# A change to a kernel

A Trainium2 kernel in raw Bass. Each change is traced through the code before it is run; then its result is given, and at the end why.

## The inputs

From the reference program:

~~~python
D_MODEL = 2048
BATCH = 1
SEQ = 256
DEPTH = 1
N_META = 16
HEAD_DIM = 64
ATTN_WIDTH = D_MODEL // 2
N_HEADS = ATTN_WIDTH // HEAD_DIM
N_KV_HEADS = N_HEADS // 4
KV_GROUP = N_HEADS // N_KV_HEADS
KV_WIDTH = N_KV_HEADS * HEAD_DIM
SSM_WIDTH = D_MODEL - ATTN_WIDTH
SSM_GROUP_CH = 16
SSM_GROUPS = SSM_WIDTH // SSM_GROUP_CH
SSM_STATE = 64
WINDOW = 128
BLOCK = 128
PAD = BLOCK - N_META
D_FF = 4 * D_MODEL
IN_WIDTH = ATTN_WIDTH + 2 * KV_WIDTH + SSM_WIDTH
NORM_EPS = 1e-6
NEG_INF = -1e30
STEP_MIN = 1e-3
STEP_MAX = 1e-1
_first_inputs = first_inputs
_narrow_inputs = first_inputs
GRID_W = 64
CTX_LEN = 256
BRANCH_WIDTH = 1024
N_BRANCH = 3
HY_WIDTH = BRANCH_WIDTH
HY_ORDER = 2
HY_CONV = 3
HY_EMB = 33
HY_BANDS = (HY_EMB - 1) // 2
HY_FILTER_HIDDEN = 64
HY_DECAY_TARGET = 1e-2
HY_FAST_DECAY = 0.3
HY_SLOW_DECAY = 1.5
HG_HEADS = 8
HG_DK = 128
HG_DV = BRANCH_WIDTH // HG_HEADS
HG_FWIDTH = HG_HEADS * HG_DK
HG_WIDTH = HG_HEADS * HG_DV
HG_F_MIN = 1e-30
DN_QK_HEADS = 4
def setup_inputs(seed=0):
    out = dict(first_inputs(seed))
    for name, value in second_inputs(seed + 1).items():
        if name != "x":
            out[name + "_2"] = value
    return out
def setup_inputs(seed=0):
    import zlib
    import numpy as np
    out = dict(_drawn_inputs(seed))
    spreads = {}
    factors = {'ssm_lambda_re': 200.0,
     'c_ctx_2': 2.767,
     'ssm_lambda_im': 28.672,
     'ssm_log_step': 29.92,
     'ssm_b_re': 38.952,
     'ssm_b_im': 39.184,
     'ssm_c_re': 39.288,
     'ssm_c_im': 38.672}
    for name, (base, spread) in spreads.items():
        noise = np.random.default_rng([zlib.crc32(name.encode()), seed]).standard_normal(out[name].shape)
        drawn = base * np.exp(spread * noise) if base else spread * noise
        out[name] = __import__('jax').numpy.asarray(drawn.astype(out[name].dtype))
    for name, factor in factors.items():
        out[name] = (out[name] * factor).astype(out[name].dtype)
    return out
~~~

## The kernel

This version passes the check below. Parts that the changes do not touch are left out, as marked.

~~~python
import numpy as np
import concourse.bass as bass
from concourse import mybir
from concourse.alu_op_type import AluOpType as ALU
F32 = mybir.dt.float32
I32 = mybir.dt.int32
U32 = mybir.dt.uint32
F32R = mybir.dt.float32r
ACT = mybir.ActivationFunctionType
AX = mybir.AxisListType
P = 128
DM = 2048
KD = DM // P
NMETA = 16
T = 256
L = T + NMETA
# ... lines 17 to 25 left out
READS = (4, 1, 0, 3, 2, 5, 6, 7, 8, 9, 10)
ADA_ROWS = 12
PI_PARTS = (6.28125, 1.9350051879882812e-3, 3.0199159819e-7)
def layout_params(i):
    def col(v):
        return np.ascontiguousarray(np.asarray(v).reshape(-1, P).T)
    def every(v):
        v = np.asarray(v).reshape(1, -1)
        return np.broadcast_to(v, (P, v.shape[1]))
# ... lines 35 to 68 left out
    offsets, at = {}, 0
# ... lines 70 to 102 left out
        half = P >> (level + 1)
# ... lines 104 to 109 left out
    offsets, at = {}, 0
# ... lines 111 to 134 left out
class Signals:
    def __init__(self, nc, known):
        self.nc, self.known, self.sems, self.value, self.marks = nc, known, {}, {}, {}
# ... lines 138 to 142 left out
    def made(self, name, *what):
        sem = self.sem(name)
        self.value[name] += 1
        if what:
            assert what not in self.marks, what
            self.marks[what] = (name, self.value[name])
        return sem, 1
# ... lines 150 to 156 left out
    def at(self, *what):
        if not self.known:
            return self.sem("vector_done"), 1
        name, value = self.known[what]
        return self.sem(name), value
    def now(self, name):
        return self.sem(name), self.value[name]
    def mark(self, name, *what):
        self.marks[what] = (name, self.value[name])
class Space:
    def __init__(self, tensor, size, at=0):
        self.tensor, self.size, self.at = tensor, size, at
# ... lines 169 to 187 left out
def every(strand):
    for _ in strand:
        pass
def beside(strand, shares, background):
    if isinstance(shares, int):
        shares = [0] + [1] * shares
    total, whole = sum(n for _, n in background), sum(shares)
    gens = [g for g, _ in background]
    due = given = 0
    for share in shares:
        due += share
        while gens and given < total * due / whole:
            try:
                next(gens[0])
                given += 1
            except StopIteration:
                gens.pop(0)
        next(strand, None)
    every(strand)
    for g in gens:
        every(g)
class Group:
    def __init__(self, name, index, w, kchunks, col, tokens, evacuate, high=None, low=None, ready=None, whole=None):
        self.name, self.index, self.kchunks, self.col, self.tokens = name, index, kchunks, col, tokens
        self.w, self.evacuate = w, evacuate
        self.high, self.low, self.ready, self.x, self.split = high, low, ready, whole, high is not None
        self.ring = []
class Kernel:
    SLOTS, COLS, HALVES = 8, 512, 5
    def __init__(self, nc, io, known, pofs, cofs):
        self.nc, self.io, self.pofs, self.cofs = nc, io, pofs, cofs
        self.s = Signals(nc, known)
        self.s.sem("vector_done")
        sb = lambda name, *shape, dt=F32: nc.alloc_sbuf_tensor(name, [P, *shape], dt)
        self.ring = sb("weights_ring", self.SLOTS, self.COLS)
        with nc.sbuf_tensor("second_cos", [P, 8, L], F32) as self.cs2, nc.sbuf_tensor("between_cos", [P, 384], F32), \
                nc.sbuf_tensor("second_sin", [P, 8, L], F32) as self.sn2:
            pass
        self.whi, self.wlo = (sb(n, self.HALVES, self.COLS, dt=F32R) for n in ("weights_hi", "weights_lo"))
        self.acc = [nc.alloc_psum_tensor(f"acc{m}", [P, 512], F32) for m in range(4)]
        self.bank = [nc.alloc_psum_tensor(f"bank{b}", [P, 512], F32) for b in range(4)]
        self.params = sb("params_sb", max(b for a, b in pofs.values()))
        self.consts = sb("consts_sb", max(b for a, b in cofs.values()))
        self.res = sb("residual", KD, L)
# ... lines 232 to 237 stand in the diff
        self.cc, self.cc_sig = sb("cc", 32), sb("cc_sig", 32)
        self.mods_row = sb("mods_row", 512)
        self.ab = sb("ab", 4, 32)
        self.whole = sb("whole_i32", 64, dt=I32)[:, :]
        sb("between", 48)
# ... lines 243 to 249 stand in the diff
        self.ident = self.c("ident")
        self.places()
        self.plan()
# ... lines 253 to 258 left out
    def space(self, at=0):
        return Space(self.arena, ARENA, at)
    def halves_space(self, at=0):
        return Space(self.arena_r, ARENA, at)
    def places(self):
        xin = Space(self.xin[:, :, :].rearrange("p a b -> p (a b)"), KD * 512)
# ... lines 265 to 270 left out
        xin.at = 12 * 512
# ... lines 272 to 341 left out
        self.hz, self.mats = a.take(2, 3072), a.take(4, 2 * T)
        self.hs, self.hd, self.kr, self.ki = (a.take(2, 1024) for _ in range(4))
# ... lines 344 to 347 left out
        self.gates, self.mtmp = a.take(8, T), a.take(4, T)
        self.branch_r = self.halves_space(a.at).take(24, 512)
    def plan(self):
        io, self.groups, order = self.io, {}, []
# ... lines 352 to 361 left out
        def gates(n, **x):
            add("gates", n, io["w_in2"][:, 11296:], n, KD, T, store_gates, **x)
        def feed_forward(up, down, evacuate):
            for half in range(2):
                for n in range(8 * half, 8 * half + 8):
                    add(up, n, io[up], n, KD, T, squared_relu, **moving(T))
                for n in range(4):
                    add(down, 4 * half + n, io[down][4096 * half:4096 * half + 4096, :], n, 32, T, evacuate,
                        high=lambda kc: self.hid[:, kc, 0:T], low=lambda kc: self.hid[:, kc, T:],
                        ready=lambda kc, half=half: ("hidden", up, 32 * half + kc))
        for n in range(5):
            add("w_in", n, io["w_in"], n, KD, L, keep_projection, **x1)
        for n in range(ADA_ROWS):
            add("w_ada", n, io["w_ada"], n, KD, 0, None)
        for n in range(2):
            add("w_glu", n, io["w_glu"], n, 8, T, keep_gate, **moving(T))
        for n in range(4):
            add("w_out", n, io["w_out"], n, KD, T, add_to_residual, **moving(T))
        feed_forward("w_up", "w_down", add_to_residual)
        for n in range(9):
            add("w_in2a", n, io["w_in2"][:, 0:4608], n, KD, 2 * T, store_state, **x2(2 * T))
        for n in READS:
            read(n, **x2(T))
# ... lines 385 to 392 stand in the diff
                    high=lambda kc, b=b: self.branch_r[:, 8 * b + kc, 0:T], low=lambda kc, b=b: self.branch_r[:, 8 * b + kc, T:])
        for n in range(4):
            add("w_out2", n, io["w_out2"], n, KD, T, gated_residual, **moving(T))
        feed_forward("w_ff1", "w_ff2", gated_residual)
        columns = []
        for n in range(ADA_ROWS, 24):
            g = Group("w_ada", n, io["w_ada"].rearrange("(c p) n -> p c n", p=P), KD, n, 0, None)
            self.groups["w_ada", n] = g
            columns += [(g, kc) for kc in range(KD)]
        self.loads, self.columns_after = [], {}
        hosts = [(g, kc) for g in order if g.name == "w_in2a" and g.index for kc in range(KD)]
        due = 0
        for i, (g, kc) in enumerate(hosts):
# ... lines 406 to 413 left out
        for n, (g, kc) in enumerate(self.loads):
# ... lines 415 to 436 left out
    def some(self, name, *numbers):
        return [self.groups[name, n] for n in numbers]
# ... lines 439 to 442 left out
def barrier(k, me, name):
    eng = {"tensor": k.nc.tensor, "vector": k.nc.vector, "scalar": k.nc.scalar}[me]
    k.s.mark(me + "_done", "end", name, me)
    for other in ("tensor", "vector", "scalar"):
        eng.wait_ge(*k.s.at("end", name, other))
def serial(k, ins, *what):
    ins.then_inc(*k.s.made("vector_done", *what))
    k.nc.vector.wait_ge(*k.s.now("vector_done"))
class Own:
    def __init__(self, k):
        self.k, self.last = k, None
    def __call__(self, ins, *what):
        ins.then_inc(*self.k.s.made("vector_done", *what))
        self.last = self.k.s.now("vector_done")
def weights_sync(k):
    sp, s = k.nc.sync, k.s
    for n, (g, kc) in enumerate(k.loads):
# ... lines 460 to 466 left out
def split_scalar(k, groups, prepare={}):
    a, s = k.nc.scalar, k.s
    for i, g in enumerate(groups):
        for kc in range(g.kchunks):
            n, whi, wlo = halves(k, g, kc)
            if i in prepare:
                prepare[i](k, g, kc)
            a.wait_ge(*s.at("weights", g.ring[kc]))
# ... lines 475 to 482 stand in the diff
    v, s = k.nc.vector, k.s
    for i, g in enumerate(groups):
        for kc in range(g.kchunks):
            n, whi, wlo = halves(k, g, kc)
            if i in prepare:
                prepare[i](k, g, kc)
# ... lines 489 to 496 stand in the diff
        evacuate_vector(k, groups[-1], m)
def split_tensor(k, groups, between={}):
    pe, s = k.nc.tensor, k.s
    for g in groups:
        for name, index in g.before:
            pe.wait_ge(*s.at("drained", name, index))
        for kc in range(g.kchunks):
            if (g.name, g.index, kc) in between:
                between[g.name, g.index, kc]()
            n, whi, wlo = halves(k, g, kc)
            xhi, xlo = g.high(kc), g.low(kc)
            if g.ready and g.col == 0:
                pe.wait_ge(*s.at(*g.ready(kc)))
            pe.wait_ge(*s.at("low", n))
            for m in range(4):
                cols = slice(m * P, (m + 1) * P)
                first, last = kc == 0 and (not g.shared or m % 2 == 0), kc == g.kchunks - 1
                pe.matmul(g.out[m], wlo[:, cols], xhi, start=first, stop=False, skip_group_check=g.shared)
                pe.matmul(g.out[m], whi[:, cols], xlo, start=False, stop=False, skip_group_check=g.shared)
                mm = pe.matmul(g.out[m], whi[:, cols], xhi, start=False, stop=last, skip_group_check=g.shared)
                if last:
                    mm.then_inc(*s.made("tensor_done", "summed", g.name, g.index, m))
                elif m == 3:
                    mm.then_inc(*s.made("tensor_done", "halves_used", n))
            if last:
                s.mark("tensor_done", "halves_used", n)
def operand_scalar(tag, src):
    def prepare(k, g, kc):
        a, s = k.nc.scalar, k.s
        a.wait_ge(*s.at("operand", tag, kc))
        a.activation(g.high(kc), src(kc), ACT.Copy).then_inc(*s.made("scalar_done", "operand_high", tag, kc))
    return prepare
def operand_vector(tag, src, make):
    def prepare(k, g, kc):
        v, s = k.nc.vector, k.s
        for c in ((0, 1) if kc == 0 else (kc + 1,)):
            if c < g.kchunks:
                make(k, c)
                s.mark("vector_done", "operand", tag, c)
        v.wait_ge(*s.at("operand_high", tag, kc))
        v.tensor_tensor(g.low(kc), src(kc), g.high(kc).bitcast(F32), ALU.subtract).then_inc(*s.made("vector_done"))
    return prepare
def made_already(k, c):
    pass
def whole_tensor(k, g):
    pe, s = k.nc.tensor, k.s
    for name, index in g.before:
        pe.wait_ge(*s.at("drained", name, index))
    for kc in range(g.kchunks):
        pe.wait_ge(*s.at("weights", g.ring[kc]))
        for m in range(4):
            last = kc == g.kchunks - 1
# ... lines 549 to 556 left out
        if last:
            s.mark("tensor_done", "ring_free", g.ring[kc])
    for m in range(4):
        yield
def whole_scalar(k, g):
    for _ in range(2 * g.kchunks):
        yield
    for m in range(4):
        g.evacuate(k, g, m)
# ... lines 566 to 578 stand in the diff
    elif g.name == "w_out" and m == 4:
        part = slice(4 * g.index, 4 * g.index + 4)
        k.nc.scalar.wait_ge(*k.s.at("residual", "w_out", 4 * g.index + 3))
        k.nc.scalar.activation(k.mix[:, part, :], k.res[:, part, NMETA:], ACT.Square).then_inc(
            *k.s.made("scalar_done", "squares", "rms2", g.index))
def copy(k, out, src):
    return k.nc.vector.tensor_scalar(out, src, 1.0, None, ALU.mult, ALU.bypass)
def drained(k, g, m):
    if m == 3:
        k.s.mark("vector_done", "drained", g.name, g.index)
def keep_projection(k, g, m):
    if m < 4:
        k.nc.vector.wait_ge(*k.s.at(*summed(g, m)))
        copy(k, k.pj[:, 4 * g.col + m, :], g.out[m]).then_inc(*k.s.made("vector_done"))
# ... lines 593 to 597 left out
        k.nc.vector.tensor_tensor(k.gl[:, c, :], k.gl[:, c, :], k.gate[:, c, :], ALU.mult).then_inc(*k.s.made("vector_done", "glu", c))
def gate_scalar(k, g, m):
    a, s, c = k.nc.scalar, k.s, 4 * g.col + m
    if m < 4:
        a.wait_ge(*s.at(*summed(g, m)))
        a.activation(k.gate[:, c, :], g.out[m], ACT.Sigmoid, bias=k.p("b_glu")[:, c:c + 1]).then_inc(*s.made("scalar_done", "glu_gate", c))
        if m == 3:
            s.mark("scalar_done", "drained", g.name, g.index)
# ... lines 606 to 610 left out
def add_to_residual(k, g, m):
    dst = k.res[:, 4 * g.col + m % 4, NMETA:]
    if m < 4:
        k.nc.vector.wait_ge(*k.s.at(*summed(g, m)))
        k.nc.vector.tensor_tensor(dst, dst, g.out[m], ALU.add).then_inc(*k.s.made("vector_done", "residual", g.name, 4 * g.index + m))
        drained(k, g, m)
def gated_residual(k, g, m):
    c, gate = 4 * g.col + m % 4, 32 if g.name == "w_out2" else 80
    dst = k.res[:, c, NMETA:]
    if m < 4:
        k.nc.vector.wait_ge(*k.s.at(*summed(g, m)))
        k.nc.vector.scalar_tensor_tensor(dst, g.out[m], k.mods[:, gate + c, 0:1], dst, ALU.mult, ALU.add).then_inc(
            *k.s.made("vector_done", "residual", g.name, 4 * g.index + m))
        drained(k, g, m)
def squared_relu(k, g, m):
# ... lines 626 to 632 left out
    if m < 4:
        tmp = k.relu[:, m, :]
        v.wait_ge(*s.at(*summed(g, m)))
        v.tensor_scalar(tmp, g.out[m], 0.0, None, ALU.max, ALU.bypass).then_inc(*s.made("vector_done", "relu", g.name, g.index, m))
        drained(k, g, m)
        v.wait_ge(*s.now("vector_done"))
        v.tensor_tensor(k.relu_sq[:, m, :], tmp, tmp, ALU.mult).then_inc(*s.made("vector_done", "relu_sq", g.name, g.index, m))
# ... lines 640 to 644 left out
def stored(k, g, m, tile, func, dst, what):
# ... lines 646 to 649 left out
    if s.value.get("stored%d" % m):
        a.wait_ge(*s.now("stored%d" % m))
    a.activation(tile, g.out[m], func).then_inc(*s.made("scalar_done"))
    if m == 3:
        s.mark("scalar_done", "drained", g.name, g.index)
    a.wait_ge(*s.now("scalar_done"))
    a.dma_start(dst.rearrange("(c p) t -> p c t", p=P)[:, 4 * g.col + m, :], tile).then_inc(
        *s.landed("stored%d" % m, what, 4 * g.col + m))
def store_state(k, g, m):
    stored(k, g, m, k.stage_a[:, m % 4, :], ACT.Copy, k.io["s_state"], "state")
def store_read(k, g, m):
    stored(k, g, m, k.stage_b[:, m % 4, :], ACT.Copy, k.io["s_read"], "read")
def store_gates(k, g, m):
    stored(k, g, m, (k.stage_b if g.index < 6 else k.stage_c)[:, m % 4, :], ACT.Sigmoid, k.io["s_gate"], "gate")
def merge_branch(k, g, m):
# ... lines 665 to 670 left out
    v.tensor_tensor(tmp, g.out[m], k.gates[:, c % 8, :], ALU.mult).then_inc(*s.made("vector_done", "gate_used", b, c))
# ... lines 672 to 674 left out
        v.tensor_tensor(k.mix[:, c, :], k.mix[:, c, :], tmp, ALU.add).then_inc(*s.made("vector_done"))
# ... lines 676 to 705 left out
    v.tensor_scalar(rs, k.bank[0][:, 0:n], 1.0 / (chunks * P), 1e-6, ALU.mult, ALU.add).then_inc(*s.made("vector_done", "mean", tag))
# ... lines 707 to 727 left out
def modulation_column(k, g, kc):
# ... lines 729 to 733 left out
    else:
        v.wait_ge(*s.at("column", g.index, kc - 1))
        ins = v.scalar_tensor_tensor(acc, k.slot(g.ring[kc]), part, acc, ALU.mult, ALU.add)
# ... lines 737 to 775 left out
    for _ in range(8):
# ... lines 777 to 782 left out
    for dst in range(2):
# ... lines 784 to 787 left out
    for _ in range(8):
# ... lines 789 to 808 left out
    for _ in range(10):
        yield
def heads_vector(k):
    v, s = k.nc.vector, k.s
    for n, (kt, c) in enumerate((kt, c) for kt in range(3) for c in range(2)):
        k0, kn = KEYS[kt]
        dst = k.vt1[0:kn, kt, 2 * P * c:2 * P * (c + 1)].rearrange("p (a b d) -> p a b d", a=2, b=2)
# ... lines 816 to 845 left out
    for n, kv, qt, half, chunk, head in attention_units(k, b):
# ... lines 847 to 859 left out
        for _ in range(3):
# ... lines 861 to 871 left out
    for n, kv, qt, half, chunk, head in attention_units(k, b):
# ... lines 873 to 888 left out
        for _ in range(5):
# ... lines 890 to 893 left out
    for n, kv, qt, half, chunk, head in attention_units(k, b):
# ... lines 895 to 924 left out
    for _ in range(5):
        yield
def states_tensor(k):
    for _ in range(8):
# ... lines 929 to 967 left out
    v.tensor_copy(k.p1[0:64, :], t0[0:64, :]).then_inc(*s.made("vector_done"))
    v.tensor_scalar(k.p1[64:, :], t1[64:, :], -1.0, None, ALU.mult, ALU.bypass).then_inc(*s.made("vector_done"))
    v.tensor_scalar(k.p2[0:64, :], t1[0:64, :], -1.0, None, ALU.mult, ALU.bypass).then_inc(*s.made("vector_done"))
# ... lines 971 to 975 left out
    v.tensor_tensor(k.l1, k.cr, p1b, ALU.mult).then_inc(*s.made("vector_done"))
    serial(k, v.tensor_tensor(k.tc, k.ci, p2b, ALU.mult))
    v.tensor_tensor(k.l1, k.l1, k.tc, ALU.add).then_inc(*s.made("vector_done"))
# ... lines 979 to 989 left out
    for _ in range(5):
# ... lines 991 to 1072 left out
    for _ in range(13):
# ... lines 1074 to 1077 left out
    for name, index in g.before:
        pe.wait_ge(*s.at("drained", name, index))
    for kc in range(g.kchunks):
# ... lines 1081 to 1088 left out
    for _ in range(17):
# ... lines 1090 to 1098 left out
    for _ in range(17):
        yield
def every_other_channel(channels, k, parity):
    for _ in range(8 * parity):
# ... lines 1103 to 1105 left out
def mixers1(k, me, heads, states, attention, channels, modulation):
    groups = [(modulation(k, k.groups["w_ada", n]), 17) for n in range(ADA_ROWS)]
# ... lines 1108 to 1124 left out
        v.tensor_tensor(part, part, y, ALU.mult).then_inc(*s.made("vector_done", "gelu_in", q))
# ... lines 1126 to 1151 left out
    if kc in (1, 2):
# ... lines 1153 to 1179 left out
    k.nc.vector.tensor_tensor(k.gl[:, c, :], k.mix[:, 8 + c, :], k.t3[:, c, :], ALU.mult).then_inc(*k.s.made("vector_done"))
# ... lines 1181 to 1237 left out
class Paced:
    def __init__(self, strand, ahead=0):
        self.strand, self.given, self.ahead = strand, 0, ahead
    def __call__(self, k, g, kc):
        step = KD * READS.index(g.index) + kc
        while self.given < (step + self.ahead - 5) * 50 / 164:
            next(self.strand, None)
            self.given += 1
# ... lines 1246 to 1256 left out
        for kc in range(KD):
# ... lines 1258 to 1337 left out
def conv_vector(k, dst, src, w, rows, bias=None):
# ... lines 1339 to 1365 left out
        v.tensor_tensor(y, y, z, ALU.mult).then_inc(*s.made("vector_done", "silu", n))
        if feat:
            v.wait_ge(*s.now("vector_done"))
            v.tensor_tensor(z, y, y, ALU.mult).then_inc(*s.made("vector_done", "len_sq", n))
# ... lines 1370 to 1372 left out
            v.tensor_scalar(z, k.bank[b][:, 0:tokens], 1.0, 1e-6, ALU.mult, ALU.add).then_inc(*s.made("vector_done", "len_mean", n))
# ... lines 1374 to 1387 left out
            v.tensor_copy(tm, k.bank[2 + b][:, :]).then_inc(*s.made("vector_done", "tokens", n))
# ... lines 1389 to 1393 left out
    for _ in range(6):
# ... lines 1395 to 1397 left out
    for _ in range(2):
# ... lines 1399 to 1407 left out
    for _ in range(6):
# ... lines 1409 to 1445 left out
    v.tensor_scalar(gl, gl, -1.0, None, ALU.mult, ALU.bypass).then_inc(*s.made("vector_done", "gl"))
# ... lines 1447 to 1449 left out
    v.tensor_copy(k.gsum, k.bank[2][:, 0:64].rearrange("p (j c) -> p j c", j=4)).then_inc(*s.made("vector_done"))
    v.wait_ge(*s.at("column_sums"))
    serial(k, v.tensor_tensor(k.mods[:, 4 * ADA_ROWS:, 0], k.bank[2][:, P:P + 96 - 4 * ADA_ROWS], k.p("b_ada")[:, 4 * ADA_ROWS:], ALU.add))
    v.tensor_scalar(k.mods[:, 64:80, 0], k.mods[:, 64:80, 0], 1.0, None, ALU.add, ALU.bypass).then_inc(*s.made("vector_done"))
# ... lines 1454 to 1468 left out
def keys_and_queries(k, r, head, half):
    keys, queries = k.hg[r]["k_at"], k.hq_at + 2 * P * (head % 2)
    first, second = (keys, queries + half) if r == 0 else (queries, keys + half)
# ... lines 1472 to 1478 left out
    h, after, before, end = hg_views(k, r)
    ev = lambda name, *x: ("hg_" + name, r, head, *x)
    for _ in range(13):
# ... lines 1482 to 1517 left out
    h, after, before, end = hg_views(k, r)
# ... lines 1519 to 1573 left out
        half = P >> (level + 1)
# ... lines 1575 to 1600 left out
def forget_scalar(k, r, head):
    a, s = k.nc.scalar, k.s
    h, after, before, end = hg_views(k, r)
# ... lines 1604 to 1608 left out
    for _ in range(7):
# ... lines 1610 to 1631 left out
    for level in range(7):
        yield
        a.wait_ge(*s.at(*ev("spans", level)))
        _, m0, m1 = half_columns(h["lev"], P >> (level + 1))
# ... lines 1636 to 1641 left out
    for _ in range(6):
# ... lines 1643 to 1725 left out
    half = P >> (level + 1)
# ... lines 1727 to 1747 left out
def delta_vector(k, r, head):
# ... lines 1749 to 1752 left out
    hd = head + 8 * r
# ... lines 1754 to 1795 left out
    for level in range(5, -1, -1):
# ... lines 1797 to 1802 left out
        if level:
            some = level_columns(flat(x), level, r)
            own(v.tensor_tensor(some, some, compact(b0, level), ALU.subtract))
        some = level_columns(flat(xt), level, 1 - r)
# ... lines 1807 to 1893 left out
    for _ in range(12):
# ... lines 1895 to 1910 left out
    v.tensor_tensor(q, q, k.hsg, ALU.mult).then_inc(*s.made("vector_done", "hg_q", head))
# ... lines 1912 to 1919 left out
    for _ in range(36):
# ... lines 1921 to 1930 left out
    v.tensor_tensor(z, z, k.dsg, ALU.mult).then_inc(*s.made("vector_done", "dn_gate", head))
# ... lines 1932 to 1934 left out
    bank, sq = (k.acc[3], k.hsq) if name == "hg" else (k.bank[1], k.dsq)
# ... lines 1936 to 1939 left out
def end_vector(k, name, head):
    v, s = k.nc.vector, k.s
    if name == "hg":
        o, sq, w, gate, dst = k.ho, k.hsq, k.p("hg_norm_w"), flat(k.hgt[head % 2]), k.branch[1][:, head, :]
        halves, bank = k.acc[2:4], k.acc[3]
    else:
        o, sq, w, gate, dst = k.do, k.dsq, k.p("dn_norm_w"), k.dzg[head % 2], k.branch[2][:, head, :]
        halves, bank = [k.bank[0], k.bank[2]], k.bank[1]
# ... lines 1948 to 1951 left out
    v.tensor_tensor(sq, o, o, ALU.mult).then_inc(*s.made("vector_done", name + "_o_sq", head))
    yield
    v.wait_ge(*s.at(name + "_o_sum", head))
    v.tensor_scalar(sq, bank[:, 0:T], 1.0 / P, 1e-6, ALU.mult, ALU.add).then_inc(*s.made("vector_done", name + "_o_mean", head))
# ... lines 1956 to 1959 left out
    v.tensor_tensor(dst, o, gate, ALU.mult).then_inc(*s.made("vector_done", name + "_end", head))
# ... lines 1961 to 1966 left out
def chain(k, name, start, strand, end, delay=0):
    for _ in range(delay):
        yield
    for head in range(8):
        before = [end(k, name, head - 1)] if head else []
        phases = 0
        for _ in lockstep(before + [strand(k, r, head) for r in range(2)] + [start(k, head)]):
# ... lines 1974 to 1981 left out
def heads2_tensor(k):
    heads2(k, hg_start_tensor, forget_tensor, dn_start_tensor, delta_tensor, end_tensor, whole_tensor)
    barrier(k, "tensor", "heads2")
def heads2_vector(k):
# ... lines 1986 to 2003 left out
    barrier(k, "vector", "heads2")
def nothing(k, g):
    for _ in range(2 * g.kchunks + 4):
        yield
def heads2_scalar(k):
# ... lines 2009 to 2020 left out
    barrier(k, "scalar", "heads2")
# ... lines 2022 to 2029 left out
def hyena_row(k, n):
    a, s, io = k.nc.scalar, k.s, k.io
    if n:
        hyena_taps(k, n)
    a.dma_start(k.row[0:1, :], io["hy_skip"][n:n + 1, :]).then_inc(*s.landed("hy_row", "hy_row", n))
# ... lines 2035 to 2037 left out
def hyena_scalar(k):
    a, s, io = k.nc.scalar, k.s, k.io
    feats, w1, w2, h64, r64 = filter_views(k)
    for m in range(4):
        a.wait_ge(*s.at("gate", 20 + m))
    for c in range(7):
        hyena_raw(k, c)
    a.dma_start(k.mats, io["dft"]).then_inc(*s.landed("hy_in"))
    a.dma_start(k.win, io["window"]).then_inc(*s.landed("hy_in"))
    a.dma_start(feats, io["feats"]).then_inc(*s.landed("hy_in"))
    a.dma_start(w1, io["hy_w1"]).then_inc(*s.landed("hy_in"))
    a.dma_start(w2, io["hy_w2"]).then_inc(*s.landed("hy_in", "hy_in"))
    hyena_taps(k, 0)
# ... lines 2051 to 2065 stand in the diff
        yield
def hyena_tensor(k):
    pe, s = k.nc.tensor, k.s
    feats, w1, w2, h64, r64 = filter_views(k)
    for c in range(24):
        if c >= 4:
            pe.wait_ge(*s.at("hy_z", c - 4))
        pe.wait_ge(*s.at("hy_conv", c))
        for j in range(2):
            mm = pe.transpose(k.bank[c % 4][:, P * j:P * j + P], k.hy_y[c % 8][:, P * j:P * j + P], k.ident)
        mm.then_inc(*s.made("tensor_done", "hy_t", c))
        yield
    pe.wait_ge(*s.at("hy_in"))
    pe.wait_ge(*s.at("hy_z", 23))
    for n, (lhs, rhs) in enumerate(((w1, feats), (w2, h64))):
        if n:
            pe.wait_ge(*s.at("hy_sin", 0))
        pe.matmul(k.bank[0][0:64, 0:T], lhs, rhs, start=True, stop=True).then_inc(*s.made("tensor_done", "hy_hidden", n))
        yield
    barrier(k, "tensor", "hy_filter")
    for n in range(2):
        yield from convolve_tensor(k, n)
        barrier(k, "tensor", "hyena%d" % n)
    for c in range(8):
        if c >= 4:
            pe.wait_ge(*s.at("hy_out", c - 4))
        for j in range(2):
            mm = pe.transpose(k.bank[c % 4][:, P * j:P * j + P], k.hz[:, j, P * c:P * c + P], k.ident)
        mm.then_inc(*s.made("tensor_done", "hy_out_t", c))
        yield
def hyena_vector(k):
    v, s, z = k.nc.vector, k.s, k.hz
    feats, w1, w2, h64, r64 = filter_views(k)
    taps = k.p("hy_conv_w").rearrange("p (j c) -> p j c", j=3)
    for c in range(24):
        v.wait_ge(*s.at("hy_raw", c))
        if c >= 8:
# ... lines 2103 to 2113 stand in the diff
        serial(k, v.tensor_scalar(r64, h64, 1.0 / (2 * np.pi), MAGIC, ALU.mult, ALU.add))
        serial(k, v.tensor_scalar(r64, r64, -MAGIC, None, ALU.add, ALU.bypass))
        for part in PI_PARTS:
            serial(k, v.scalar_tensor_tensor(h64, r64, -part, h64, ALU.mult, ALU.add))
        v.tensor_scalar(h64, h64, 3.1415925, -3.1415925, ALU.min, ALU.max).then_inc(*s.made("vector_done", "hy_reduced", n))
        yield
    barrier(k, "vector", "hy_filter")
    for n in range(2):
        yield from convolve_vector(k, n)
        barrier(k, "vector", "hyena%d" % n)
    for c in range(8):
        v.wait_ge(*s.at("hy_out_t", c))
# ... lines 2126 to 2135 stand in the diff
    return buf[:, j, 512 * half:512 * half + 512]
def transform_tensor(k, n, name, mat, src):
    pe, s = k.nc.tensor, k.s
    for m in range(2):
        for half in range(2):
            pe.wait_ge(*s.at("hy_bank", n, name, 2 * m + half))
            for j in range(2):
# ... lines 2143 to 2157 stand in the diff
    pe.wait_ge(*s.at("hy_row", n))
    for m in range(2):
# ... lines 2160 to 2170 left out
    for half in range(2):
        pe.wait_ge(*s.at("hy_bank", n, "last", half))
        for j in range(2):
            mm = pe.matmul(k.bank[half][0:1, :], fwd_im[:, j, 0:1], half_of(k.hs, j, half), start=j == 0, stop=j == 1)
        mm.then_inc(*s.made("tensor_done", "hy_last", n, half))
# ... lines 2176 to 2179 left out
    pe.wait_ge(*s.at("hy_spectrum", n))
# ... lines 2181 to 2187 left out
def convolve_vector(k, n):
    v, s, z = k.nc.vector, k.s, k.hz
    hs, hd, kr, ki, win, row = k.hs, k.hd, k.kr, k.ki, k.win, k.row[0:1, :]
    v.wait_ge(*s.at("hy_row", n))
    for m in range(2):
        for half in range(2):
            sl, tmp = slice(512 * half, 512 * half + 512), kr[:, 0, 512 * half:512 * half + 512]
# ... lines 2195 to 2199 left out
            v.tensor_tensor(hs[:, m, sl], bf[:, :], tmp, ALU.add).then_inc(*s.made("vector_done"))
            serial(k, v.tensor_tensor(hd[:, m, sl], bf[:, :], tmp, ALU.subtract), "hy_taps", n, m, half)
            yield
    serial(k, v.tensor_tensor(hs, hs, win, ALU.mult))
    v.tensor_tensor(hd, hd, win, ALU.mult).then_inc(*s.made("vector_done"))
# ... lines 2205 to 2221 stand in the diff
    serial(k, v.tensor_tensor(ki, ur, ki, ALU.mult))
    serial(k, v.tensor_tensor(ui, ui, kr, ALU.mult))
    serial(k, v.tensor_tensor(ur, ur, kr, ALU.mult))
    serial(k, v.tensor_tensor(ur, ur, tmp, ALU.subtract))
    serial(k, v.tensor_tensor(ui, ui, ki, ALU.add))
    v.tensor_copy(ui[0:1, 0, :], row).then_inc(*s.made("vector_done", "hy_spectrum", n))
    yield
    for m in range(2):
        for half in range(2):
            gate = z[:, m, 1024 * (n + 1) + 512 * half:1024 * (n + 1) + 512 * half + 512]
# ... lines 2232 to 2245 stand in the diff
    a, s = k.nc.scalar, k.s
    b, c = divmod(n, 16)
    if n >= 8:
        a.wait_ge(*s.at("gate_used", (n - 8) // 16, (n - 8) % 16))
    a.dma_start(k.gates[:, c % 8, :], chunk_of(k, "s_gate", n)).then_inc(*s.landed("gate_in%d" % (c % 8), "gate_in", b, c))
def branch_scalar(b):
    def prepare(k, g, kc):
        a, s = k.nc.scalar, k.s
        if g.index % 4 == 0:
            a.activation(g.high(kc), k.branch[b][:, kc, :], ACT.Copy).then_inc(*s.made("scalar_done", "operand_high", "branch%d" % b, kc))
# ... lines 2256 to 2260 left out
def merge_scalar(k):
# ... lines 2262 to 2267 left out
    barrier(k, "scalar", "merge")
def merge_tensor(k):
    split_tensor(k, merge_groups(k))
    barrier(k, "tensor", "merge")
def merge_vector(k):
    split_vector(k, merge_groups(k), {4 * b: operand_vector("branch%d" % b, lambda kc, b=b: k.branch[b][:, kc, :], made_already)
                                      for b in range(3)})
    barrier(k, "vector", "merge")
# ... lines 2276 to 2287 left out
def layernorm_vector(k, tag, x, gain):
# ... lines 2289 to 2295 left out
    v.wait_ge(*s.at("sum", tag))
# ... lines 2297 to 2302 left out
def modulate_and_scale(k, x, c):
    k.nc.vector.wait_ge(*k.s.at("normed", "ln1", c))
    modulate(k, x, k.mix, c, 48, 64, 0)
    k.nc.vector.wait_ge(*k.s.now("vector_done"))
    k.nc.vector.tensor_scalar(x[:, c, :], x[:, c, :], ALPHA, None, ALU.mult, ALU.bypass).then_inc(*k.s.made("vector_done"))
def output2_tensor(k):
    x = k.res[:, :, NMETA:]
    split_tensor(k, k.some("w_out2", *range(4)))
    barrier(k, "tensor", "w_out2")
    layernorm_tensor(k, "ln1", x, k.mix)
    split_tensor(k, k.feed_forward("w_ff1", "w_ff2"))
    barrier(k, "tensor", "w_ff2")
    layernorm_tensor(k, "ln2", x, k.mix)
def output2_scalar(k):
    a, s, x = k.nc.scalar, k.s, k.res[:, :, NMETA:]
    split_scalar(k, k.some("w_out2", *range(4)), {0: operand_scalar("w_out2", lambda kc: k.mix[:, kc, :])})
    barrier(k, "scalar", "w_out2")
    layernorm_scalar(k, "ln1", x, k.mix[:, :, :], k.p("ln1_b"))
    split_scalar(k, k.feed_forward("w_ff1", "w_ff2"), {0: operand_scalar("w_ff1", lambda kc: k.mix[:, kc, :])})
    barrier(k, "scalar", "w_ff2")
    layernorm_scalar(k, "ln2", x, k.mix[:, :, :], k.p("ln2_b"))
def output2_vector(k):
    v, s, x = k.nc.vector, k.s, k.res[:, :, NMETA:]
    serial(k, v.tensor_scalar(x, x, ALPHA, None, ALU.mult, ALU.bypass))
    split_vector(k, k.some("w_out2", *range(4)), {0: operand_vector("w_out2", lambda kc: k.mix[:, kc, :], made_already)})
    barrier(k, "vector", "w_out2")
    layernorm_vector(k, "ln1", x, k.p("ln1_g"))
    make = lambda k, c: modulate_and_scale(k, x, c)
    split_vector(k, k.feed_forward("w_ff1", "w_ff2"), {0: operand_vector("w_ff1", lambda kc: k.mix[:, kc, :], make)})
    barrier(k, "vector", "w_ff2")
    layernorm_vector(k, "ln2", x, k.p("ln2_g"))
def tensor_program(k):
    project1_tensor(k)
    mixers1_tensor(k)
# ... lines 2337 to 2343 stand in the diff
    project1_vector(k)
    mixers1_vector(k)
# ... lines 2346 to 2352 stand in the diff
    project1_scalar(k)
    mixers1_scalar(k)
# ... lines 2355 to 2361 stand in the diff
    sp, s = k.nc.sync, k.s
    weights_sync(k)
# ... lines 2364 to 2367 left out
    sp.wait_ge(*s.now("out"))
# ... lines 2369 to 2376 left out
def kernel(**inputs):
# ... lines 2378 to 2399 left out
    def built(known):
        nc = bacc.Bacc("TRN2", target_bir_lowering=False, num_devices=1, dynamic_dma_scratch_size=2048)
        io = {k: nc.dram_tensor("in_" + k, v.shape, F32, kind="ExternalInput").ap() for k, v in arrays.items()}
        io |= {k: nc.dram_tensor("out_" + k, s, F32, kind="ExternalOutput").ap() for k, s in outs.items()}
        io |= {k: nc.dram_tensor(k, s, F32, kind="Internal").ap() for k, s in scratch.items()}
        return nc, program(nc, io, known, pofs, cofs)
    _, known = built({})
# ... lines 2407 to 2410 left out
~~~

## The check

Each version is built for the chip and then run in the instruction-level simulator with its race detector on. The run must end, and the outputs must be finite and agree with the reference within bounds. A version can fail by a data race, a semaphore race, a deadlock, NaN or inf, wrong values, a read of memory that it has not written, or a refusal by the build. The simulator fills memory that was never written with NaN and refuses most reads of bytes that still belong to an earlier tile. The race detector takes semaphore waits and drains, with what follows from them, as order. Queue order serves between TensorE's matmuls and transposes, except in the row-tile case below; on another engine it does not order a compute instruction's write after an earlier compute instruction's read, whatever the distance. It also counts as data races, when nothing orders them, two engines on one PSUM bank and 32-partition quadrant, reads included; two matmuls from different row tiles of one tiling mode into one bank and quadrant; and two Pool instructions in which different Q7 cores both read or both write the same 16 partitions, the cores being counted from each operand's start partition. A wait on an engine's compute instruction covers its earlier compute instructions. Most reads of SBUF or PSUM bytes last written under another tensor's name are refused, padding included.

## Change 1, to the kernel above

~~~diff
--- before.py
+++ after.py
@@ -232,6 +232,8 @@
         with nc.sbuf_tensor("moving_halves", [P, KD, 512], F32R) as self.xin_r:
             pass
         self.xin = sb("moving", KD, 512)
+        with nc.sbuf_tensor("mixed_halves", [P, 16, T], F32R) as mix_r:
+            pass
         self.mix = sb("mixed", 16, T)
         self.rstd = sb("rstd", L)
         self.mods = sb("mods", 96, 2)
@@ -243,7 +245,10 @@
         with nc.sbuf_tensor("arena_halves", [P, ARENA], F32R) as self.arena_r:
             pass
         self.arena = sb("arena", ARENA)
+        with nc.sbuf_tensor("level_halves", [P, 14, T], F32R) as level_r:
+            pass
         self.level_own = sb("level_masks", 7, 512)
+        self.x3_hi = [mix_r[:, kc, :] if kc < 12 else level_r[:, kc - 12, :] for kc in range(KD)]
         masks = self.c("masks").rearrange("p (r l t) -> p r l t", r=2, l=7)
         self.masks = [masks[:, r] for r in range(2)]
         self.upto = [self.c("upto")[:, P * r:P * r + P] for r in range(2)]
@@ -385,8 +390,10 @@
         whole = dict(whole=lambda kc: self.xin[:, kc, 0:T])
         for n in range(11, 13):
             read(n, **whole)
-        for n in range(12):
+        for n in range(6):
             gates(n, **whole)
+        for n in range(6, 12):
+            gates(n, high=lambda kc: self.x3_hi[kc], low=lambda kc: self.xin_r[:, kc, 0:T])
         for b in range(3):
             for n in range(4):
                 add("w_branch", 4 * b + n, io["w_branch%d" % b], n, 8, T, merge_branch,
@@ -475,8 +482,8 @@
             if n >= k.HALVES:
                 a.wait_ge(*s.at("halves_used", n - k.HALVES))
             a.activation(whi, k.slot(g.ring[kc]), ACT.Copy).then_inc(*s.made("scalar_done", "high", n))
-            if i and 2 <= kc < 7:
-                evacuate_scalar(k, groups[i - 1], kc - 2)
+            if i and kc - behind(groups[i - 1]) in range(5):
+                evacuate_scalar(k, groups[i - 1], kc - behind(groups[i - 1]))
     for m in range(5):
         evacuate_scalar(k, groups[-1], m)
 def split_vector(k, groups, prepare={}, after={}):
@@ -489,8 +496,8 @@
             v.wait_ge(*s.at("high", n))
             v.tensor_tensor(wlo, k.slot(g.ring[kc]), whi.bitcast(F32), ALU.subtract).then_inc(*s.made("vector_done", "low", n))
             s.mark("vector_done", "ring_free", g.ring[kc])
-            if i and 2 <= kc < 7:
-                evacuate_vector(k, groups[i - 1], kc - 2)
+            if i and kc - behind(groups[i - 1]) in range(5):
+                evacuate_vector(k, groups[i - 1], kc - behind(groups[i - 1]))
             for column, c in after.get((g.index, kc), ()) if g.name == "w_in2a" else ():
                 modulation_column(k, column, c)
     for m in range(5):
@@ -566,13 +573,15 @@
         yield
 def summed(g, m):
     return "summed", g.name, g.index, m | 1 if g.shared else m
+def behind(g):
+    return 7 if g.evacuate is store_gates else 2
 def evacuate_vector(k, g, m):
-    if g.evacuate not in (store_state, store_read):
+    if g.evacuate not in (store_state, store_read, store_gates):
         g.evacuate(k, g, m)
 def evacuate_scalar(k, g, m):
     if g.evacuate is squared_relu:
         square_high(k, g, m)
-    elif g.evacuate in (store_state, store_read):
+    elif g.evacuate in (store_state, store_read, store_gates):
         g.evacuate(k, g, m)
     elif g.evacuate is keep_gate:
         gate_scalar(k, g, m)
@@ -2051,15 +2060,23 @@
     for c in range(24):
         if c < 17:
             hyena_raw(k, c + 7)
-        yield
+        if c >= 2:
+            hyena_kept(k, c - 2)
+        yield
+    hyena_kept(k, 22)
+    hyena_kept(k, 23)
     for n in range(2):
         a.wait_ge(*s.at("hy_reduced", n))
         a.activation(h64, h64, ACT.Sin).then_inc(*s.made("scalar_done", "hy_sin", n))
         yield
     barrier(k, "scalar", "hy_filter")
+    hyena_row(k, 0)
     for n in range(2):
-        hyena_row(k, n)
-        for _ in range(27):
+        yield from convolve_scalar(k, n)
+        if n == 0:
+            a.wait_ge(*s.at("hy_spectrum", n))
+            hyena_row(k, 1)
+        for _ in range(4):
             yield
         barrier(k, "scalar", "hyena%d" % n)
     for _ in range(8):
@@ -2103,11 +2120,7 @@
             v.wait_ge(*s.at("hy_t", c - 8))
         conv_vector(k, k.hy_y[c % 8], k.hy_raw[c % 8], lambda j: taps[:, j, c:c + 1], 4, k.p("hy_conv_b")[:, c:c + 1])
         s.mark("vector_done", "hy_conv", c)
-        if c >= 2:
-            hyena_kept(k, c - 2)
-        yield
-    hyena_kept(k, 22)
-    hyena_kept(k, 23)
+        yield
     for n, bias in enumerate(("hy_b1", "hy_b2")):
         v.wait_ge(*s.at("hy_hidden", n))
         serial(k, v.tensor_scalar(h64, k.bank[0][0:64, 0:T], k.p(bias)[0:64, :], None, ALU.add, ALU.bypass))
@@ -2126,10 +2139,10 @@
         v.tensor_copy(k.branch[0][:, c, :], k.bank[c % 4][:, 0:T]).then_inc(*s.made("vector_done", "hy_out", c))
         yield
 def hyena_kept(k, c):
-    v, s = k.nc.vector, k.s
-    v.wait_ge(*s.at("hy_t", c))
-    copy(k, k.hz[:, :, P * c:P * c + P], k.bank[c % 4][:, 0:T].rearrange("p (j t) -> p j t", j=2)).then_inc(
-        *s.made("vector_done", "hy_z", c))
+    a, s = k.nc.scalar, k.s
+    a.wait_ge(*s.at("hy_t", c))
+    a.activation(k.hz[:, :, P * c:P * c + P], k.bank[c % 4][:, 0:T].rearrange("p (j t) -> p j t", j=2), ACT.Copy).then_inc(
+        *s.made("scalar_done", "hy_z", c))
 def matrices(k):
     return [k.mats[:, i, :].rearrange("p (a b) -> p a b", a=2) for i in range(4)]
 def half_of(buf, j, half):
@@ -2143,15 +2156,30 @@
                 mm = pe.matmul(k.bank[2 * m + half][:, :], mat[:, j, P * m:P * m + P], half_of(src, j, half), start=j == 0, stop=j == 1)
             mm.then_inc(*s.made("tensor_done", "hy_" + name, n, m, half))
             yield
-def transform_vector(k, n, name, dst, following):
-    v, s = k.nc.vector, k.s
+def transform_scalar(k, n, name, dst, following):
+    a, s = k.nc.scalar, k.s
     for m in range(2):
         for half in range(2):
-            v.wait_ge(*s.at("hy_" + name, n, m, half))
-            v.tensor_copy(half_of(dst, m, half), k.bank[2 * m + half][:, :]).then_inc(*s.made("vector_done"))
+            a.wait_ge(*s.at("hy_" + name, n, m, half))
+            a.activation(half_of(dst, m, half), k.bank[2 * m + half][:, :], ACT.Copy).then_inc(*s.made("scalar_done"))
             for f in following:
-                s.mark("vector_done", "hy_bank", n, f, 2 * m + half)
-            yield
+                s.mark("scalar_done", "hy_bank", n, f, 2 * m + half)
+            yield
+def convolve_scalar(k, n):
+    a, s = k.nc.scalar, k.s
+    for _ in range(4):
+        yield
+    yield from transform_scalar(k, n, "kr", k.kr, ["ki"])
+    yield from transform_scalar(k, n, "ki", k.ki, ["last", "ur"])
+    for half in range(2):
+        a.wait_ge(*s.at("hy_last", n, half))
+        a.activation(k.ki[0:1, 0, 512 * half:512 * half + 512], k.bank[half][0:1, :], ACT.Copy).then_inc(*s.made("scalar_done"))
+        s.marks["hy_bank", n, "ur", half] = ("scalar_done", s.value["scalar_done"])
+        yield
+    yield from transform_scalar(k, n, "ur", k.hs, ["ui"])
+    yield from transform_scalar(k, n, "ui", k.hd, [])
+    s.mark("scalar_done", "hy_transformed", n)
+    yield
 def convolve_tensor(k, n):
     pe, s, h64 = k.nc.tensor, k.s, k.hidden[0:64, :]
     fwd_re, fwd_im, inv_re, inv_im = matrices(k)
@@ -2205,17 +2233,10 @@
     v.tensor_tensor(hs[0:1, 0, :], hs[0:1, 0, :], row, ALU.add).then_inc(*s.made("vector_done", "hy_sum_difference", n))
     for b in range(4):
         s.mark("vector_done", "hy_bank", n, "kr", b)
-    yield from transform_vector(k, n, "kr", kr, ["ki"])
-    yield from transform_vector(k, n, "ki", ki, ["last", "ur"])
-    for half in range(2):
-        v.wait_ge(*s.at("hy_last", n, half))
-        v.tensor_copy(ki[0:1, 0, 512 * half:512 * half + 512], k.bank[half][0:1, :]).then_inc(*s.made("vector_done"))
-        s.marks["hy_bank", n, "ur", half] = ("vector_done", s.value["vector_done"])
+    for _ in range(18):
         yield
     ur, ui, tmp = hs, hd, k.w3
-    yield from transform_vector(k, n, "ur", ur, ["ui"])
-    yield from transform_vector(k, n, "ui", ui, [])
-    v.wait_ge(*s.now("vector_done"))
+    v.wait_ge(*s.at("hy_transformed", n))
     serial(k, v.tensor_tensor(tmp, ui, ki, ALU.mult))
     serial(k, v.tensor_copy(row, tmp[0:1, 0, :]))
     serial(k, v.memset(tmp[0:1, 0, :], 0.0))
@@ -2232,14 +2253,44 @@
             v.wait_ge(*s.at("hy_back", n, m, half))
             v.tensor_tensor(half_of(z, m, half), k.bank[2 * m + half][:, :], gate, ALU.mult).then_inc(*s.made("vector_done"))
             yield
-def hyena_shares():
-    convolution = [1, 1, 1, 9] + [1.6] * 18 + [19] + [0] * 4
-    shares = [16] + [2] * 24 + [6, 11] + 2 * convolution + [1] * 8
-    shares[53] = 6
-    return shares
-def hyena2(k, me, hyena, whole):
-    beside(hyena(k), hyena_shares(), [(whole(k, g), 36) for g in k.some("gates", *range(6, 12))])
-    barrier(k, me, "hyena")
+def hyena_steps():
+    convolution = [0.6, 0.6, 0.6, 8] + [0.4] * 18 + [13] + [0] * 4
+    shares = [10] + [1.5] * 24 + [5, 8] + 2 * convolution
+    at = [90 * sum(shares[:i + 1]) / sum(shares) for i in range(len(shares))]
+    return at + [6 * KD - 4 + c / 2 for c in range(8)]
+class Hyena:
+    def __init__(self, strand, ahead=0):
+        self.strand, self.at, self.given, self.ahead = strand, hyena_steps(), 0, ahead
+    def __call__(self, k, g, kc):
+        step = KD * (g.index - 6) + kc + self.ahead
+        while self.given < len(self.at) and self.at[self.given] <= step:
+            next(self.strand, None)
+            self.given += 1
+def hyena2_groups(k):
+    return k.some("gates", *range(6, 12))
+def hyena2_scalar(k):
+    hyena = Hyena(hyena_scalar(k))
+    def first(k, g, kc):
+        hyena(k, g, kc)
+        k.nc.scalar.activation(g.high(kc), k.xin[:, kc, 0:T], ACT.Copy).then_inc(*k.s.made("scalar_done", "operand_high", "gates", kc))
+    split_scalar(k, hyena2_groups(k), {0: first, **{i: hyena for i in range(1, 6)}})
+    every(hyena.strand)
+    barrier(k, "scalar", "hyena")
+def hyena2_tensor(k):
+    hyena = Hyena(hyena_tensor(k), 4)
+    split_tensor(k, hyena2_groups(k), {("gates", g.index, kc): lambda g=g, kc=kc: hyena(k, g, kc)
+                                       for g in hyena2_groups(k) for kc in range(KD)})
+    every(hyena.strand)
+    barrier(k, "tensor", "hyena")
+def hyena2_vector(k):
+    hyena = Hyena(hyena_vector(k))
+    lows = operand_vector("gates", lambda kc: k.xin[:, kc, 0:T], made_already)
+    def first(k, g, kc):
+        hyena(k, g, kc)
+        lows(k, g, kc)
+    split_vector(k, hyena2_groups(k), {0: first, **{i: hyena for i in range(1, 6)}})
+    every(hyena.strand)
+    barrier(k, "vector", "hyena")
 def merge_groups(k):
     return k.some("w_branch", *range(12))
 def merge_gate(k, n):
@@ -2337,7 +2388,7 @@
     output1_tensor(k)
     project2_tensor(k)
     heads2_tensor(k)
-    hyena2(k, "tensor", hyena_tensor, whole_tensor)
+    hyena2_tensor(k)
     merge_tensor(k)
     output2_tensor(k)
 def vector_program(k):
@@ -2346,7 +2397,7 @@
     output1_vector(k)
     project2_vector(k)
     heads2_vector(k)
-    hyena2(k, "vector", hyena_vector, nothing)
+    hyena2_vector(k)
     merge_vector(k)
     output2_vector(k)
 def scalar_program(k):
@@ -2355,7 +2406,7 @@
     output1_scalar(k)
     project2_scalar(k)
     heads2_scalar(k)
-    hyena2(k, "scalar", hyena_scalar, whole_scalar)
+    hyena2_scalar(k)
     merge_scalar(k)
     output2_scalar(k)
 def sync_program(k):
~~~

### Trace

1. Hunks in order.
 - `mixed_halves` F32R [P,16,T] released ahead of `mixed`; `level_halves` [P,14,T] ahead of `level_masks`; `x3_hi` takes 12 chunks of the first and 4 of the second.
 - Gates 6–11 become split groups: high in `x3_hi`, low in `xin_r[:, kc, 0:T]`.
 - Both split loops evacuate at `kc - behind(...)`: 7 for `store_gates`, else 2. `store_gates` goes to the scalar side.
 - `hyena_kept` (bank to `hz`), the four transforms and the "last" row move from Vector to Scalar. `hyena_row(k, 1)` moves ahead of the `hyena0` barrier.
 - `convolve_vector` yields 18 times and waits `hy_transformed`.
 - `Hyena`, with `hyena_steps`, paces the strand by chunk; TensorE has `ahead` 4. The three programs call the new functions.

2. Space. `mixed` is 16·256·4 = 16384 bytes, `mixed_halves` the same. `level_masks` is 7·512·4 = 14336, and 14·256·4 = 14336. Each alias is released before its successor, so nothing grows.

3. New operands: who writes `x3_hi` and the lows? Scalar's `first` writes `g.high(kc)` from `k.xin`, making `"operand_high", "gates", kc`. Vector waits on that and writes `xin_r[:, kc, 0:T]` over the bytes it subtracts from. Scalar's read of `xin` is thus finished before the overwrite, and VectorE reads and writes the same addresses elementwise. TensorE has no `ready`, but waits `"low", n`, a later Vector instruction which follows the low write, which follows the high write. Chunk 0, chunk 8 and chunk 15 behave alike; groups 7–11 only read. Each name read by the matmul is the name last written. Old readers of `xin` as whole operands end at the `heads2` barrier. Does `stage_c` or a hyena view lie in `mix` chunks 0–11? `places()` is left out; the printed lines show no such overlap, and merge rewrites `mix` only after the `hyena` barrier.

4. Evacuation banks. Could a group's `before` be its immediate predecessor? Then chunk 5 of Scalar would need `halves_used` of chunk 0, held behind a drain at kc 10. The old offset drained m=3 at kc 5, after that same `halves_used` wait, so split groups of this shape needed alternating outputs already. The assignment lines are left out; the retained split code supports the alternate layout.

5. Pace counts. A convolution list has 4+18+1+4 = 27 entries and sums to 1.8+8+7.2+13 = 30. Shares total 10+36+13+60 = 119, in 81 entries; with 8 more, 89. Vector yields 24+2+54+8 = 88. Scalar yields 24+2, then per convolution 4+18+1+4 = 27, then 8: also 88. Segment 0 falls at 7.56, hence step 8; segment 80 at 90; the last eight at 92 to 95.5. `every` takes whatever remains.

6. Can the pace deadlock? Take TensorE blocked at chunk t−4 on a segment that Vector or Scalar issues at step t. TensorE has done chunks through t−5. Scalar reaching step t has issued high t−1, which needs `halves_used` t−6. That is done, with one chunk to spare. Vector needs only high t−1 and its own earlier lows. At the ends: segment 0 is TensorE chunk 4, others' step 8, needing use of chunk 2, done. Segment 80 is chunk 86 against step 90, needing chunk 84, done.

7. Does `behind` 7 suffice? Scalar at step 16i+7 waits for TensorE's chunk 16i−1, which is blocked at most by segments due by 16i+3. Those are issued four steps earlier. At i = 1 that is 23 against 15 and 19; at i = 5 it is 87 against 79 and 83. The drain at kc 10 comes before group i+1 starts. The final evacuation waits for chunk 95, whose segments reach 99: TensorE's c=7 transpose, segment 87, needs `hy_out` 3 from Vector segment 83, issued by step 93. No cycle.

8. Same-segment handshakes. Segment 24: Scalar does kept 22 and 23, then waits `hy_reduced` 0; TensorE waits `hy_z` 23, then makes `hy_hidden` 0; Vector makes `hy_reduced`. That order is acyclic. Segment 26: all meet the `hy_filter` barrier, then Scalar issues row 0, which Vector and TensorE await. Segment 48: Scalar marks `hy_transformed` without waiting; Vector makes `hy_spectrum`; Scalar waits for it in segment 49. Barrier `hyena0` is segment 53 for both Scalar and Vector.

9. PSUM in the moved copies. Transpose c waits `hy_z` c−4, now on scalar_done, and hidden waits `hy_z` 23. `kr` waits Vector's `hy_bank` marks; `ki` waits Scalar's `kr` marks; "last" and `ur` wait Scalar's `ki` marks, with `ur` banks 0 and 1 re-marked after the last row. `ui` waits `ur`. The back transform waits `hy_spectrum`, after `hy_transformed`. Each read-to-write handover carries a wait. The Trainium skill's PSUM page calls any two engines on one bank and quadrant a collision; gates run on `acc` if step 4's layout holds, hyena on `bank`.

10. SBUF in the moved copies. Vector's use of `kr` as scratch precedes `hy_sum_difference`, which TensorE awaits before making `hy_kr`. Scalar's `ur` copy into `hs` follows `hy_ur`; by the skill's TensorE page matmuls complete in program order, so reads of `hs` by `kr` and "last" are over. `hd` is read by `ki`, ahead of `ui`. The single-row write over `ki` waits `hy_last`, which waited for the first copy. Vector reads all four after `hy_transformed`, marked after the last copy. Its `hz` reads lie past the `hy_filter` barrier. Scalar may write PSUM copies to SBUF, three-dimensional patterns included.

11. Early `hyena_row(k, 1)`. It overwrites `row`, and presumably weights in `w3`, which also serves as `tmp`. Is any reader left? `tmp` is last read before `hy_spectrum`; `row` is read by the instruction that makes it, and Scalar waits for it. TensorE's tap reads precede Vector's tap arithmetic. The body of `hyena_taps` is left out; the printed back phase reads `hz` and banks only.

12. Weighing. No race, cycle or unwritten read follows from the printed lines. The riskiest access is the in-place low in `xin_r`, closed by `v.wait_ge(*s.at("operand_high", tag, kc))`. The riskiest pace is closed by `behind` 7 against `ahead` 4. Unseen placement of views in `mix` and of outputs in PSUM leaves the doubt. A pass is expected.

Verdict before the run: it passes the check (chance of passing: 77 in 100).

### Result

The version passed the check. It also gave the right result on a Trainium2 chip.

## Why change 1 passed

A near version deadlocked:

~~~text
DeadlockException: Deadlock detected!
simulate(): machine quiescent with 44 timeline(s) still parked — deadlock:
  core 0 I-23057: parked on SemWait { wait: SyncWait { sync_type: semaphore, id: 110, ant_name: Some("scalar_done"), wait_mode: sem_ge_imm, wait_value: Some(2284), wait_reg: None }, receive_overhead_ns: 29 }
  core 0 I-3136: parked on SemWait { wait: SyncWait { sync_type: semaphore, id: 100, ant_name: Some("vector_done"), wait_mode: sem_ge_imm, wait_value: Some(4015), wait_reg: None }, receive_overhead_ns: 0 }
[cut]
~~~

From that version to this one:

~~~diff
--- before.py
+++ after.py
@@ -483,6 +483,6 @@
                 a.wait_ge(*s.at("halves_used", n - k.HALVES))
             a.activation(whi, k.slot(g.ring[kc]), ACT.Copy).then_inc(*s.made("scalar_done", "high", n))
-            if i and 2 <= kc < 7:
-                evacuate_scalar(k, groups[i - 1], kc - 2)
+            if i and kc - behind(groups[i - 1]) in range(5):
+                evacuate_scalar(k, groups[i - 1], kc - behind(groups[i - 1]))
     for m in range(5):
         evacuate_scalar(k, groups[-1], m)
@@ -497,6 +497,6 @@
             v.tensor_tensor(wlo, k.slot(g.ring[kc]), whi.bitcast(F32), ALU.subtract).then_inc(*s.made("vector_done", "low", n))
             s.mark("vector_done", "ring_free", g.ring[kc])
-            if i and 2 <= kc < 7:
-                evacuate_vector(k, groups[i - 1], kc - 2)
+            if i and kc - behind(groups[i - 1]) in range(5):
+                evacuate_vector(k, groups[i - 1], kc - behind(groups[i - 1]))
             for column, c in after.get((g.index, kc), ()) if g.name == "w_in2a" else ():
                 modulation_column(k, column, c)
@@ -574,4 +574,6 @@
 def summed(g, m):
     return "summed", g.name, g.index, m | 1 if g.shared else m
+def behind(g):
+    return 7 if g.evacuate is store_gates else 2
 def evacuate_vector(k, g, m):
     if g.evacuate not in (store_state, store_read, store_gates):
~~~

The riskiest place is the scalar evacuation of one gates group inside the next, because Scalar there waits for TensorE while both also advance the hyena strands. `Hyena(hyena_tensor(k), 4)` makes TensorE run every segment due by chunk + 4 before that chunk's matmuls.

At the old offset, group i's Scalar reaches step 16i + 2 and waits, in lines of `stored` that are left out above, for the sum of chunk 16i − 1. TensorE cannot start that chunk until segments due by 16i + 3 are through.

For i = 2, segment 24 is due at (10 + 24·1.5)·90/119 = 34.79. TensorE meets it before chunk 31 and waits `s.at("hy_z", 23)`. Scalar issues `hyena_kept(k, 23)` only at step 35, but stands at step 34 waiting for chunk 31. That is a cycle.

`return 7 if g.evacuate is store_gates else 2` moves the wait to step 39, after segment 24. The deciding rule comes from the code: an engine runs its stream in order, and the wait must follow whatever the segments run before the awaited chunk wait for from that engine.

The near run's message fits. A parked wait on `scalar_done` is likely TensorE's `hy_z` wait, though the message does not name the pair. The wait on `vector_done` is likely downstream. Vector never evacuates `store_gates`, so its changed offset is inert for these groups.

The trace in hindsight. The forecast was right. Step 7 decided it: Scalar's wait at 16i + 7 stands past the 16i + 3 that chunk 16i − 1 needs, 23 against 19 at i = 1 and 87 against 83 at i = 5. It did not work i = 2 at offset 2, where segment 24 at 34.79 closes the cycle, but its inequality covers it.

Steps 3, 4 and 11 rested on left-out lines: the placement of views in `places()`, the output layout and `before`, and the body of `hyena_taps`. The simulator pass shows no race or stale read from them in that run, and the chip run gave the right result.

To carry over. When a strand is paced by chunk and one engine runs it several chunks ahead, check each wait on that engine's sum: the waiting engine must already have issued whatever the segments run before the awaited chunk wait for from it. Having issued all of those segments itself is enough where everything that they wait for from it is issued within them.
